# A change to a kernel

A Trainium2 kernel in Tile for eight cores. Each change is traced through the code before it is run; then its result is given, and at the end why.

## The inputs

From the reference program:

~~~python
D_MODEL = 1024
BATCH = 1
SEQ = 512
DEPTH = 1
HEAD_DIM = 64
N_DIFF_HEADS = 4
DIFF_V_DIM = 2 * HEAD_DIM
DIFF_QK_WIDTH = N_DIFF_HEADS * 2 * HEAD_DIM
DIFF_WIDTH = N_DIFF_HEADS * DIFF_V_DIM
N_FOX_HEADS = 8
FOX_WIDTH = N_FOX_HEADS * HEAD_DIM
MIX_WIDTH = DIFF_WIDTH + FOX_WIDTH
IN_PROJ_WIDTH = 2 * DIFF_QK_WIDTH + DIFF_WIDTH + 3 * FOX_WIDTH + N_FOX_HEADS
SPLIT_POINTS = (DIFF_QK_WIDTH, 2 * DIFF_QK_WIDTH, 2 * DIFF_QK_WIDTH + DIFF_WIDTH,
                2 * DIFF_QK_WIDTH + DIFF_WIDTH + FOX_WIDTH,
                2 * DIFF_QK_WIDTH + DIFF_WIDTH + 2 * FOX_WIDTH,
                2 * DIFF_QK_WIDTH + DIFF_WIDTH + 3 * FOX_WIDTH)
Q_BLOCK = 128
N_BUCKETS = 32
MAX_DISTANCE = 128
PEER_HEADS = 8
PEER_QUERY_DIM = 256
PEER_HALF_DIM = PEER_QUERY_DIM // 2
PEER_N_KEYS = 128
PEER_N_EXPERTS = PEER_N_KEYS * PEER_N_KEYS
PEER_TOPK = 16
PEER_CHUNK = 128
EPS = 1e-6
NEG_INF = -1e30
kernel_name = "hymba_diff_fox_peer_block"
def setup_float32(seed: int = 0) -> dict:
    key = jax.random.key(0)
    ks = jax.random.split(key, 24)
    D = D_MODEL
    nrm = lambda k, shape, s: jax.random.normal(k, shape, jnp.float32) * s
    gain = lambda k, shape: 1.0 + nrm(k, shape, 0.02)
    return {
        "x": nrm(ks[0], (BATCH, SEQ, D), 1.0),
        "c": nrm(ks[1], (BATCH, D), 1.0),
        "rel_bias": nrm(ks[2], (N_BUCKETS, N_DIFF_HEADS), 0.5),
        "w_ada": nrm(ks[3], (DEPTH, D, 6 * D), 0.5 * D ** -0.5),
        "b_ada": nrm(ks[4], (DEPTH, 6 * D), 0.02),
        "g_pre_mix": gain(ks[5], (DEPTH, D)),
        "g_post_mix": gain(ks[6], (DEPTH, D)),
        "w_in": nrm(ks[7], (DEPTH, D, IN_PROJ_WIDTH), D ** -0.5),
        "b_f": 1.0 + nrm(ks[8], (DEPTH, N_FOX_HEADS), 0.5),
        "lam_q1": nrm(ks[9], (DEPTH, HEAD_DIM), 0.1),
        "lam_k1": nrm(ks[10], (DEPTH, HEAD_DIM), 0.1),
        "lam_q2": nrm(ks[11], (DEPTH, HEAD_DIM), 0.1),
        "lam_k2": nrm(ks[12], (DEPTH, HEAD_DIM), 0.1),
        "g_subln": gain(ks[13], (DEPTH, DIFF_V_DIM)),
        "w_o": nrm(ks[14], (DEPTH, MIX_WIDTH, D), MIX_WIDTH ** -0.5),
        "g_pre_ffn": gain(ks[15], (DEPTH, D)),
        "g_post_ffn": gain(ks[16], (DEPTH, D)),
        "w_pq": nrm(ks[17], (DEPTH, D, PEER_HEADS * PEER_QUERY_DIM), D ** -0.5),
        "sub_keys": nrm(ks[18], (DEPTH, 2, PEER_N_KEYS, PEER_HALF_DIM), PEER_HALF_DIM ** -0.5),
        "peer_u": nrm(ks[19], (DEPTH, PEER_N_EXPERTS, D), D ** -0.5),
        "peer_v": nrm(ks[20], (DEPTH, PEER_N_EXPERTS, D), D ** -0.5),
    }
def setup_float32(seed=0):
    import zlib
    import numpy as np
    out = dict(_drawn_inputs(seed))
    spreads = {}
    factors = {'lam_q1': 3.218, 'lam_k1': 5.74, 'g_post_ffn': 8.0}
    for name, (base, spread) in spreads.items():
        noise = np.random.default_rng([zlib.crc32(name.encode()), seed]).standard_normal(out[name].shape)
        drawn = base * np.exp(spread * noise) if base else spread * noise
        out[name] = __import__('jax').numpy.asarray(drawn.astype(out[name].dtype))
    for name, factor in factors.items():
        out[name] = (out[name] * factor).astype(out[name].dtype)
    return out
def setup_inputs():
    return {k: jnp.asarray(v).astype(jnp.bfloat16) for k, v in setup_float32(0).items()}
~~~

## The kernel

This version passes the check below. Parts that the changes do not touch are left out, as marked.

~~~python
import math
import numpy as np
import concourse.bass as bass
from concourse import mybir
F32 = mybir.dt.float32
F32R = mybir.dt.float32r
BF = mybir.dt.bfloat16
U32 = mybir.dt.uint32
ALU = mybir.AluOpType
ACTF = mybir.ActivationFunctionType
AX = mybir.AxisListType
CORES = [list(range(8))]
EPS = 1e-6
NEG = -1e30
ALL8 = ("core_a", "core_b", "hbm")
def input_shard_spec():
    return {
        "w_ada": (None, ALL8, None),
        "c": (None, ALL8),
        "peer_u": (None, ALL8, None),
        "peer_v": (None, ALL8, None),
    }
def _bucket(dist):
    d = max(dist, 1)
    if dist < 16:
        return dist
    return min(31, 16 + int(math.log(d / 16.0) / math.log(8.0) * 16 + 1e-9))
def _constants():
    import ml_dtypes
# ... lines 30 to 34 left out
    iota = np.tile(np.arange(128), (128, 1))
    oh = np.zeros((33, 640), np.float32)
    for v in range(640):
        oh[_bucket(511 - v) if v <= 511 else 32, v] = 1.0
    bf = ml_dtypes.bfloat16
    return {
        "identF": ident,
        "blkF": blk,
        "identB": ident.astype(bf),
        "restB": np.concatenate([mask, iota, tri, ones], axis=1).astype(bf),
        "oh": oh.astype(bf),
    }
def kernel(tc, ins, outs):
    nc = tc.nc
    out = outs[0]
    pid = nc.partition_id()
    V, S, G, T, SP = nc.vector, nc.scalar, nc.gpsimd, nc.tensor, nc.sync
    cd = {k: nc.inline_tensor(v, name="const_" + k) for k, v in _constants().items()}
    with (
        tc.sbuf_pool(name="sb", bufs=1) as sb,
        tc.psum_pool(name="ps", bufs=1) as pp,
        tc.tile_pool(name="dr", bufs=1, space=bass.MemoryType.DRAM) as dr,
        tc.manual_schedule(),
    ):
        PSB = {"sp": 2, "tp": 2, "op": 1, "up": 1, "m1": 1, "m2": 1}
        def tile(shape, dt, name, tag="", bufs=None):
            if tag:
                return sb.tile(shape, dt, name=name, tag=tag, bufs=bufs)
            return sb.tile(shape, dt, name=name)
        def bank(name, tag, dt=F32):
            return pp.tile([128, 512 if dt == F32 else 1024], dt, name=name, tag=tag, bufs=PSB[tag])
        def exchange(dst, src, shared, **kw):
            with tc.collective(replica_groups=CORES, shared_outs=shared, sems=1) as cc:
                inc = cc.remote_dma_broadcast_einops(dst, src, remote_sem=cc.sems[0], **kw)
                cc.wait_inc(cc.sems[0], inc, acquire=shared)
        def rstd_of(dst, src, n):
            S.activation(dst, src, ACTF.Ln, bias=epsT[:], scale=1.0 / n)
            S.activation(dst, dst, ACTF.Exp, scale=-0.5)
        S.preload_act_table_set("natural_log_exp_and_others")
        cT = tile([128, 1], BF, "cT")
        SP.dma_start(out=cT[:], in_=ins["c"][0, :].unsqueeze(1))
        wada1 = tile([128, 2048], BF, "wada1", tag="e4")
        SP.dma_start(out=wada1[:], in_=ins["w_ada"][0, :, 0:2048])
        x_sb = tile([128, 4, 1024], BF, "x_sb", tag="x_sb")
        for tt in range(4):
            SP.dma_start(out=x_sb[:, tt, :], in_=ins["x"][0, tt * 128:(tt + 1) * 128, :])
        identTB = tile([128, 128], BF, "identTB")
        SP.dma_start(out=identTB[:], in_=cd["identB"][:, :])
        win = tile([128, 8, 450], BF, "win", tag="win")
        wsrc = ins["w_in"][0].rearrange("(k p) c -> p k c", p=128)
        p64 = pid * 64
        wcols = (
            (0, 1536 + p64, 64),
            (64, p64, 64),
            (128, 2048 + p64, 64),
            (192, 512 + p64, 64),
            (256, 2560 + p64, 64),
            (320, 1024 + (pid // 2) * 128, 128),
            (448, 3072 + pid, 1),
        )
        def load_win(n):
            dst, src, w = wcols[n]
            SP.dma_start(out=win[:, :, dst:dst + w], in_=wsrc[:, :, bass.ds(src, w)])
        ohT = tile([33, 640], BF, "ohT")
        rb = tile([33, 1], BF, "rb")
        vecs = tile([56, 128], BF, "vecs", tag="lj")
        SP.dma_start(out=ohT[:], in_=cd["oh"][:, :])
        SP.dma_start(out=rb[0:32, :], in_=ins["rel_bias"][:, bass.ds(pid // 2, 1)])
        SP.dma_start(out=vecs[0:8, :], in_=ins["g_pre_mix"][0, :].rearrange("(k p) -> k p", p=128))
        SP.dma_start(out=vecs[8:56, :], in_=ins["b_ada"][0, :].rearrange("(k p) -> k p", p=128))
        gate_d = dr.tile([4, 8], BF, name="gate_d")
        def hold(n, ap):
            SP.dma_start(out=gate_d[n:n + 1, :], in_=ap)
        identB, ohB = identTB[:], ohT[:]
        identT = tile([128, 128], F32, "identT")
        G.tensor_copy(identT[:], identB)
        identF = identT[:]
        epsT = tile([128, 1], F32, "epsT")
        V.memset(epsT[:], EPS)
        zrow = tile([1, 256], BF, "zrow")
        V.memset(zrow[:], 0.0)
        eT = tile([128, 32], F32, "eT")
        V.memset(eT[:], math.e)
        nhT = tile([128, 1], F32, "nhT")
        V.memset(nhT[:], -0.5)
        sg = tile([128, 4], F32, "sg")
        V.tensor_scalar(sg[:, 0:1], cT[:], -1.0, 80.0, ALU.mult, ALU.min)
        S.activation(sg[:, 1:2], sg[:, 0:1], ACTF.Exp)
        V.tensor_scalar(sg[:, 1:2], sg[:, 1:2], 1.0, None, ALU.add)
        V.reciprocal(sg[:, 2:3], sg[:, 1:2])
        V.tensor_tensor(sg[:, 3:4], sg[:, 2:3], cT[:], ALU.mult)
        shl = tile([128, 2], BF, "shl")
        V.tensor_copy(shl[:, 0:1], sg[:, 3:4])
        V.tensor_tensor(shl[:, 1:2], sg[:, 3:4], shl[:, 0:1], ALU.subtract)
        ssq = tile([128, 4], F32, "ssq")
        junk = tile([128, 1024], BF, "junk", tag="kT")
        junk2 = tile([128, 1024], BF, "junk2", tag="cumB")
        def stat(tt):
            if tt % 2 == 0:
                S.activation(junk[:], x_sb[:, tt, :], ACTF.Square, accum_out=ssq[:, tt:tt + 1])
            else:
                V.tensor_tensor_reduce(junk2[:], x_sb[:, tt, :], x_sb[:, tt, :], 1.0, 0.0, ALU.mult, ALU.add, ssq[:, tt:tt + 1])
        def mod_part(w, n, name):
            m_ps = bank(name + "ps", "m2")
            for j in range(n):
                T.matmul(m_ps[:, j * 2:j * 2 + 2], lhsT=w[:, j * 128:(j + 1) * 128], rhs=shl[:], start=True, stop=True)
            loc = tile([128, n], F32, name + "l")
            V.tensor_reduce(loc[:], m_ps[:, 0:2 * n].rearrange("p (j t) -> p j t", t=2), AX.X, ALU.add)
            every = tile([128, 8, n], F32, name + "a")
            exchange(every[:], loc[:], [every[:]], repeat="R p f -> S p R f")
            if n == 16:
                hold(3, loc[0:1, 0:4].bitcast(BF))
                for i in range(4):
                    load_win(i)
            return every
        mod1 = mod_part(wada1, 16, "mo1")
        wm_ps = bank("wm_ps", "op")
        for n in range(40):
            T.matmul(wm_ps[:, 0:128], lhsT=x_sb[:, 0, 0:128], rhs=x_sb[:, 0, 128:256], start=True, stop=True)
        for tt in range(3):
            stat(tt)
        ssq2 = tile([128, 2], F32, "ssq2")
        S.activation(junk[:, 0:512], x_sb[:, 3, 0:512], ACTF.Square, accum_out=ssq2[:, 0:1])
        V.tensor_tensor_reduce(
            junk2[:, 0:512], x_sb[:, 3, 512:1024], x_sb[:, 3, 512:1024], 1.0, 0.0, ALU.mult, ALU.add, ssq2[:, 1:2]
        )
        V.tensor_tensor(ssq[:, 3:4], ssq2[:, 0:1], ssq2[:, 1:2], ALU.add)
        rbB = tile([33, 128], BF, "rbB")
        V.memset(rbB[32:33, :], NEG)
        V.tensor_copy(rbB[0:32, :], rb[0:32, :].broadcast_to([32, 128]))
        rv = tile([128, 640], F32, "rv", tag="vS")
        rps = [bank("rp", "up"), bank("rp", "m1")]
        for n, (o, w) in enumerate(((0, 512), (512, 128))):
            T.matmul(rps[n][:, 0:w], lhsT=rbB[:], rhs=ohB[:, o:o + w], start=True, stop=True)
        vT_ps = bank("vT_ps", "m2", BF)
        T.transpose(vT_ps[:, 0:56], vecs[:], identB[0:56, 0:56])
        warm_ps = bank("warm", "op")
        for n in range(16):
            T.matmul(warm_ps[:, 0:128], lhsT=x_sb[:, 0, 0:128], rhs=x_sb[:, 0, 128:256], start=True, stop=True)
        rst = tile([128, 4], F32, "rst")
        rstd_of(rst[:], ssq[:], 1024)
        dg = tile([128, 4, 2, 128], BF, "dg", tag="kT")
        for tt in range(4):
            S.activation(dg[:, tt, 0, :], identB, ACTF.Copy, scale=rst[:, tt:tt + 1])
            V.scalar_tensor_tensor(dg[:, tt, 1, :], identB, rst[:, tt:tt + 1], dg[:, tt, 0, :], ALU.mult, ALU.subtract)
        vT = tile([128, 80], F32, "vT")
        V.tensor_copy(vT[:, 24:80], vT_ps[:, 0:56])
        gpost1, gpre2, gpost2, gpre1 = (vT[:, i * 8:i * 8 + 8] for i in range(4))
        for n, (o, w) in enumerate(((0, 512), (512, 128))):
            V.tensor_copy(rv[:, o:o + w], rps[n][:, 0:w])
        rv_d = dr.tile([128 * 640], F32, name="rv_d")
        SP.dma_start(out=rv_d[:].rearrange("(p w) -> p w", w=640), in_=rv[:])
        for n in range(4, 7):
            load_win(n)
        bfc = tile([128, 1], BF, "bfc")
        SP.dma_start(out=bfc[:], in_=ins["b_f"][0:1, bass.ds(pid, 1)].broadcast_to([128, 1]))
        hT = tile([128, 8, 512], F32R, "hT", tag="t16a")
        xtags = ("sp", "tp", "m2", "sp", "tp", "m1")
        xps = {}
        def xmat(k):
            xp = bank("xp", xtags[k % 6])
            xps[k] = xp
            for tt in range(4):
                for z in range(2):
                    T.matmul(
                        xp[:, tt * 128:(tt + 1) * 128],
                        lhsT=x_sb[:, tt, k * 128:(k + 1) * 128],
                        rhs=dg[:, tt, z, :],
                        start=z == 0,
                        stop=z == 1,
                    )
        def xevac(k):
            xp = xps[k]
            if k % 2 == 0:
                S.activation(hT[:, k, :], xp[:], ACTF.Identity, bias=sh1[:, k:k + 1], scale=a1[:, k:k + 1])
            else:
                V.tensor_scalar(hT[:, k, :], xp[:], a1[:, k:k + 1], sh1[:, k:k + 1], ALU.mult, ALU.add)
        for k in range(6):
            xmat(k)
        mod = tile([128, 48], F32, "mod")
        V.tensor_reduce(mod[:, 0:16], mod1[:].rearrange("p r j -> p j r"), AX.X, ALU.add)
        V.tensor_tensor(mod[:, 0:16], mod[:, 0:16], vT[:, 32:48], ALU.add)
        sh1, sc1, gt1, sh2, sc2, gt2 = (mod[:, i * 8:i * 8 + 8] for i in range(6))
        mv = tile([128, 4, 8], F32, "mv")
# ... lines 219 to 224 left out
        UT = tile([128, 8, 2048], BF, "UT")
        us = [tile([128, 4, 1024], BF, f"us{i}", tag=f"wq{i}") for i in range(4)]
        wpq = []
        def load_u(e):
            SP.dma_start(out=us[e // 4][:, e % 4, :], in_=ins["peer_u"][0, e * 128:(e + 1) * 128, :])
        ups = {}
        def flip(es, tags, w=0):
            for e, tag in zip(es, tags):
                up = bank("up", tag, BF)
                ups[e] = up
                for _ in range(w):
                    T.transpose(up[:, 0:128], identB, identB)
                for k in range(8):
                    T.transpose(up[:, k * 128:(k + 1) * 128], us[e // 4][:, e % 4, k * 128:(k + 1) * 128], identB)
        def unflip(es, engs):
            for e, eng in zip(es, engs):
                dst = UT[:, :, e * 128:(e + 1) * 128]
                src = ups[e][:].rearrange("p (k c) -> p k c", k=8)
                if eng == 0:
                    V.tensor_copy(dst, src)
                else:
                    S.activation(dst, src, ACTF.Copy)
        def load_wpq(i):
            wpq.append(tile([128, 2, 2048], BF, f"wpq{i}", tag=f"wq{i}"))
            for k in range(2):
                SP.dma_start(out=wpq[i][:, k, :], in_=ins["w_pq"][0, (i * 2 + k) * 128:(i * 2 + k + 1) * 128, :])
        Tz = tile([128, 512], F32, "Tz", tag="Tz")
        SP.dma_start(out=Tz[:], in_=rv_d[127:127 + 128 * 639].rearrange("(p w) -> p w", w=639)[:, 0:512])
        load_u(0)
        load_u(1)
        blkT = tile([128, 128], F32, "blkT")
        SP.dma_start(out=blkT[:], in_=cd["blkF"][:, :])
        restB = tile([128, 512], BF, "restB")
        SP.dma_start(out=restB[:], in_=cd["restB"][:, :])
        blkF = blkT[:]
        i2 = tile([128, 128, 16], BF, "i2", tag="e4")
        maskB, iotaB, triB, onesB = (restB[:, i * 128:(i + 1) * 128] for i in range(4))
        G.tensor_copy(i2[:], iotaB.unsqueeze(2).broadcast_to([128, 128, 16]))
        for e in range(2, 12):
            load_u(e)
        wada2 = tile([128, 4096], BF, "wada2", tag="h2a")
        for hf in range(2):
            SP.dma_start(
                out=wada2[:, hf * 2048:(hf + 1) * 2048], in_=ins["w_ada"][0, :, 2048 + hf * 2048:4096 + hf * 2048]
            )
        wod = tile([128, 4, 1024], BF, "wod", tag="x_sb")
        wof = tile([128, 8, 1024], BF, "wof", tag="wof")
        for h in range(4):
            SP.dma_start(out=wod[:, h, :], in_=ins["w_o"][0, h * 128:(h + 1) * 128, :])
        wof_q = [(f, hf) for f in range(0, 8, 2) for hf in range(2)]
        def load_wof():
            f, hf = wof_q.pop(0)
            SP.dma_start(
                out=wof[hf * 64:(hf + 1) * 64, f:f + 2, :],
                in_=ins["w_o"][0, 512 + f * 64:640 + f * 64, :].rearrange("(k p) c -> p k c", p=64),
            )
        lams = tile([128, 4, 64], BF, "lams")
        gsub = tile([128, 1], BF, "gsub")
        vecs2 = tile([24, 128], BF, "vecs2")
        xo = tile([64, 1024], BF, "xo")
        skr = tile([128, 2, 128], BF, "skr")
        for n, k in enumerate(("lam_q1", "lam_k1", "lam_q2", "lam_k2")):
            SP.dma_start(out=lams[:, n, :], in_=ins[k][0:1, :].broadcast_to([128, 64]))
            load_wof()
        SP.dma_start(out=gsub[:], in_=ins["g_subln"][0, :].unsqueeze(1))
        for n, k in enumerate(("g_post_mix", "g_pre_ffn", "g_post_ffn")):
            SP.dma_start(out=vecs2[n * 8:(n + 1) * 8, :], in_=ins[k][0, :].rearrange("(k p) -> k p", p=128))
            load_wof()
        for g in range(2):
            SP.dma_start(out=xo[g * 32:(g + 1) * 32, :], in_=ins["x"][0, bass.ds(g * 256 + pid * 32, 32), :])
        load_wof()
        SP.dma_start(out=skr[:], in_=ins["sub_keys"][0].rearrange("a n d -> n a d"))
        for k in range(8):
            xevac(k)
# ... lines 299 to 303 left out
        zf = tile([128, 8, 4], F32, "zf")
        for n, (dst, sc) in enumerate(((qT, 0.125), (kT, 1.0))):
            pj = bank("pj", "sp")
            for k in range(8):
# ... lines 308 to 311 left out
        def att_q(qt, kind):
            n = (qt + 1) * 128
            qs = slice(qt * 128, n)
            pb = slice(64, 128) if kind == 0 else slice(0, 64)
            sp = bank("sp", "sp")
            T.matmul(sp[:, 0:n], lhsT=qT[pb, qs], rhs=kT[pb, 0:n], start=True, stop=kind == 0)
            if kind == 1:
                T.matmul(sp[:, qs], lhsT=identB, rhs=maskB, start=False, stop=True)
            unit[qt, kind] = sp
# ... lines 321 to 333 left out
        def att_z(qt, kind):
            n = (qt + 1) * 128
            mx, pr = unit[qt, kind]
            V.reciprocal(mx[:, 3:4], mx[:, 2:3])
            dz = tile([128, 128], F32R, "dz", tag="dz", bufs=2)
            V.tensor_scalar(dz[:], identB, mx[:, 3:4], None, ALU.mult)
            unit[qt, kind] = [mx, pr, dz]
# ... lines 341 to 350 left out
        def att_c(qt, kind):
            n = (qt + 1) * 128
            tp, pt = unit[qt, kind]
            if kind == 0:
                V.tensor_copy(pt[:, 0:n], tp[:, 0:n])
            else:
                S.activation(pt[:, 0:n], tp[:, 0:n], ACTF.Copy)
        def att_v(qt, kind):
            tp, pt = unit[qt, kind]
            op = bank("op", "op")
            vo = 128 if kind == 0 else 0
            for kb in range(qt + 1):
                T.matmul(op[:, 0:128], lhsT=vS[:, kb, vo:vo + 128], rhs=pt[:, kb * 128:(kb + 1) * 128], start=kb == 0, stop=kb == qt)
            d0 = (qt % 2) * 4
            S.activation(
                os_[qt // 2][:, d0:d0 + 4, kind, :], op[:, 0:128].rearrange("p (a b) -> p a b", a=4), ACTF.Copy
            )
        h2a = tile([128, 2, 8, 8, 32], BF, "h2a", tag="h2a")
        x1 = tile([128, 8, 64], F32, "x1")
        def b8(v):
            return v.unsqueeze(2).broadcast_to([128, 8, 32])
        def bt(v):
            return v.unsqueeze(1).broadcast_to([128, 8, 32])
        def ssq8(src, name):
            sq = tile([128, 32, 8], F32, name, tag="sq8")
            S.activation(sq[:].rearrange("p t k -> p k t"), src, ACTF.Square)
            sr_ = tile([128, 32], F32R, name + "s", tag="s8", bufs=2)
            with nc.allow_low_precision("sums accumulate in float32"):
                V.tensor_reduce(sr_[:], sq[:], AX.X, ALU.add)
            p = bank(name + "p", "m1")
            T.matmul(p[:, 0:32], lhsT=onesR[:], rhs=sr_[:], start=True, stop=True)
            return p
        def rs8(p, name):
            r = tile([128, 32], F32, name + "r", tag="r8", bufs=2)
            rstd_of(r[:], p[:, 0:32], 1024)
            return r
        st = [dict(), dict()]
        def swap(g):
            orx = tile([128, 8, 2, 32], F32, "orx", tag="orx", bufs=2)
            st[g]["orx"] = orx
            exchange(
                orx[:].rearrange("p s k t -> p s (k t)"),
                os_[g][:].rearrange("p s k t -> p s (k t)"),
                [orx[:]],
                rearrange="R p S f -> S p R f",
            )
        def seg1a(g):
            orx = st[g]["orx"]
            odc = tile([128, 4, 32], F32, "odc", tag="odc", bufs=2)
            ov = orx[:].rearrange("p (h m) k t -> p h m k t", m=2)
            V.scalar_tensor_tensor(odc[:], ov[:, :, 1, 0, :], nlam[:], ov[:, :, 0, 0, :], ALU.mult, ALU.add)
            fhl = tile([128, 8, 32], BF, "fhl", tag="fhl", bufs=2)
            S.activation(fhl[:], orx[:, :, 1, :], ACTF.Copy)
            osq = tile([128, 128], F32R, "osq", tag="osq")
            S.activation(osq[:], odc[:].rearrange("p h t -> p (h t)"), ACTF.Square)
            V.tensor_tensor(fhl[64:128], orx[64:128, :, 1, :], fhl[64:128], ALU.subtract)
            oq_ps = bank("oq_ps", "up" if g == 0 else "op")
            T.matmul(oq_ps[:, 0:128], lhsT=onesR[:], rhs=osq[:], start=True, stop=True)
            st[g]["f"], st[g]["o"] = fhl, (odc, oq_ps)
        def seg1b(g):
            odc, oq_ps = st[g]["o"]
            ors = tile([128, 4, 32], F32, "ors", tag="ors")
            rstd_of(ors[:].rearrange("p h t -> p (h t)"), oq_ps[:, 0:128], 128)
            odn = tile([128, 4, 32], F32, "odn", tag="odn")
            V.scalar_tensor_tensor(odn[:], odc[:], g08[:], ors[:], ALU.mult, ALU.mult)
            dhl = tile([128, 2, 4, 32], BF, "dhl", tag="dhl", bufs=2)
            V.tensor_copy(dhl[:, 0], odn[:])
            V.tensor_tensor(dhl[:, 1], odn[:], dhl[:, 0], ALU.subtract)
            st[g]["d"] = dhl
        def seg2f(g):
            fhl = st[g]["f"]
            y_ps = bank("y_ps", "m2")
            st[g]["y"] = y_ps
            T.matmul(y_ps[:, 0:256], lhsT=zrow[:, 0:128], rhs=zrow[:], start=True, stop=False)
            for k in range(8):
                o = y_ps[:, k * 32:(k + 1) * 32]
                ks = slice(k * 128, (k + 1) * 128)
                for f in range(8):
                    T.matmul(o, lhsT=wof[:, f, ks], rhs=fhl[:, f, :], start=False, stop=False)
        def seg2d(g):
            dhl, y_ps = st[g]["d"], st[g]["y"]
            for k in range(8):
                o = y_ps[:, k * 32:(k + 1) * 32]
                ks = slice(k * 128, (k + 1) * 128)
                for h in range(4):
                    for z in range(2):
                        last = k == 7 and h == 3 and z == 1
                        T.matmul(o, lhsT=wod[:, h, ks], rhs=dhl[:, z, h, :], start=False, stop=last)
            st[g]["yv"] = y_ps[:, 0:256].rearrange("p (k t) -> p k t", k=8)
        def seg2b(g):
            yv = st[g]["yv"]
            st[g]["yp"] = ssq8(yv, "ysq")
            yt = tile([128, 8, 32], F32, "yt", tag="yt", bufs=2)
            V.tensor_tensor(yt[:], yv, b8(gg1), ALU.mult)
            st[g]["yt"] = yt
        def seg3a(g):
            yt = st[g]["yt"]
            yr = rs8(st[g]["yp"], "ysq")
            x1g = x1[:, :, g * 32:(g + 1) * 32]
            V.tensor_tensor(yt[:], yt[:], bt(yr[:]), ALU.mult)
            V.tensor_tensor(x1g, yt[:], xoT[:, :, g * 32:(g + 1) * 32], ALU.add)
            st[g]["xp"] = ssq8(x1g, "xsq")
            V.tensor_tensor(yt[:], x1g, b8(a2), ALU.mult)
        def seg4(g):
            h2 = st[g]["yt"]
            xr = rs8(st[g]["xp"], "xsq")
            V.tensor_tensor(h2[:], h2[:], bt(xr[:]), ALU.mult)
            hhl = tile([128, 2, 8, 32], BF, "hhl", tag="hhl", bufs=2)
            V.tensor_tensor(hhl[:, 0], h2[:], b8(sh2), ALU.add)
            exchange(
                h2a[:, g].rearrange("p r k t -> p r (k t)"),
                hhl[:, 0].rearrange("p k t -> p (k t)"),
                [h2a[:, g]],
                repeat="R p f -> S p R f",
            )
            V.tensor_tensor(h2[:], h2[:], b8(sh2), ALU.add)
            V.tensor_tensor(hhl[:, 1], h2[:], hhl[:, 0], ALU.subtract)
            st[g]["hhl"] = hhl
        def queries(g, b):
            hhl = st[g]["hhl"]
            if b == 0:
                st[g]["qhl"] = tile([128, 2, 16, 32], BF, "qhl", tag="qT" if g == 0 else "odc2")
            qhl = st[g]["qhl"]
            if True:
                qp = bank("qp", "up" if b == 0 else "m1")
                for m in range(8):
                    hp = b * 8 + m
# ... lines 478 to 489 left out
        def scores(g):
            qhl = st[g]["qhl"]
            sc_ps = bank("sc_ps", "tp")
            for h in range(8):
                hg, hh = divmod(h, 2)
                for p in range(2):
                    i = hh * 2 + p
                    for z in range(2):
                        T.matmul(
                            sc_ps[hg * 32:(hg + 1) * 32, i * 128:(i + 1) * 128],
                            lhsT=qhl[:, z, h * 2 + p, :],
                            rhs=skT[:, p, :],
                            start=z == 0,
                            stop=z == 1,
                            tile_position=(0, hg * 32),
                        )
            return sc_ps
        def route_a(sc_ps):
            sv = tile([128, 2, 2, 16], F32, "sv", tag="sv")
            si = tile([128, 2, 2, 16], U32, "si", tag="si")
            for hh in range(2):
                a = [sv[:, hh, p, 0:8] for p in range(2)]
                b = [sv[:, hh, p, 8:16] for p in range(2)]
                src = [sc_ps[:, (hh * 2 + p) * 128:(hh * 2 + p + 1) * 128] for p in range(2)]
                tmp = [tile([128, 128], F32, "tk", tag="tk", bufs=2) for p in range(2)]
                for p in range(2):
                    V.max(a[p], src[p])
                for p in range(2):
                    V.match_replace(tmp[p][:], a[p], src[p], NEG)
                for p in range(2):
                    V.max_index(si[:, hh, p, 0:8], a[p], src[p])
                for p in range(2):
                    V.max(b[p], tmp[p][:])
                for p in range(2):
                    V.max_index(si[:, hh, p, 8:16], b[p], tmp[p][:])
            sr = tile([128, 2, 2, 16, 16], BF, "sr", tag="sbf", bufs=2)
            for p in range(2):
                S.activation(sr[:, p], si[:, :, p, :].unsqueeze(3).broadcast_to([128, 2, 16, 16]), ACTF.Copy)
            return sv, si, sr
        def route_b(args):
            sv, si, sr = args
            cand = tile([128, 2, 112], F32, "cand", tag="cand")
            V.memset(cand[:, :, 64:112].rearrange("p h (b a) -> p h b a", b=3)[:, :, :, 0:4], NEG)
            V.tensor_tensor(
                cand[:, :, 0:64].rearrange("p h (a b) -> p h a b", a=4),
                sv[:, :, 0, 0:4].unsqueeze(3).broadcast_to([128, 2, 4, 16]),
                sv[:, :, 1, :].unsqueeze(2).broadcast_to([128, 2, 4, 16]),
                ALU.add,
            )
            V.tensor_tensor(
                cand[:, :, 64:112].rearrange("p h (b a) -> p h b a", b=3)[:, :, :, 4:16],
                sv[:, :, 0, 4:16].unsqueeze(2).broadcast_to([128, 2, 3, 12]),
                sv[:, :, 1, 0:3].unsqueeze(3).broadcast_to([128, 2, 3, 12]),
                ALU.add,
            )
            tv = tile([128, 2, 16], F32, "tv", tag="tv")
            pos = tile([128, 2, 16], U32, "pos", tag="pos")
            a = [tv[:, hh, 0:8] for hh in range(2)]
            b = [tv[:, hh, 8:16] for hh in range(2)]
            src = [cand[:, hh, :] for hh in range(2)]
            tmp = [tile([128, 128], F32, "tk", tag="tk", bufs=2)[:, 0:112] for hh in range(2)]
            for hh in range(2):
                V.max(a[hh], src[hh])
# ... lines 553 to 556 left out
            gx = tile([128, 2, 16], F32, "gx", tag="gx")
            V.tensor_tensor(gx[:], tv[:], tv[:, :, 0:1].broadcast_to([128, 2, 16]), ALU.subtract)
            G.tensor_tensor(gx[:].rearrange("p h k -> p (h k)"), eT[:], gx[:].rearrange("p h k -> p (h k)"), ALU.pow)
            for hh in range(2):
# ... lines 561 to 578 left out
            V.tensor_tensor(
                eq[:],
                ab[:].rearrange("q p (h k) -> q (p h) k", h=2).unsqueeze(2).broadcast_to([128, 4, 16, 16]),
                i2[:, 0:16, :].unsqueeze(1).broadcast_to([128, 4, 16, 16]),
                ALU.is_equal,
            )
            V.tensor_tensor(eq[:], eq[:], sr[:].rearrange("q p h c k -> q (p h) c k"), ALU.mult)
            with nc.allow_low_precision("small integers are exact in bf16"):
                for w in (8, 4, 2):
# ... lines 588 to 590 left out
                )
            return X3, gx, gz
        def turn(g, X3, js):
            x3_ps = bank("x3_ps", "op")
            for hg in range(4):
                r = slice(hg * 32, (hg + 1) * 32)
                for j in js:
                    T.matmul(
                        x3_ps[r, j * 32:(j + 1) * 32],
                        lhsT=X3[r, j, :],
                        rhs=identB[r, r],
                        start=True,
                        stop=True,
                        tile_position=(hg * 32, hg * 32),
                    )
            lo, hi = js[0] * 32, js[-1] * 32 + 32
            V.tensor_copy(xts[g][:].rearrange("p a t -> p (a t)")[:, lo:hi], x3_ps[:, lo:hi])
        xts = [tile([128, 3, 32], BF, "xt", tag="xt", bufs=2) for _ in range(2)]
        def route_c(g, args):
            turn(g, args[0], (0, 1))
        def route_g(g, args):
            X3, gx, gz = args
            V.tensor_reduce(gz[:, 0, :], gx[:], AX.X, ALU.add)
            V.reciprocal(gz[:, 1, :], gz[:, 0, :])
            V.tensor_tensor(
                X3[:, 2, :].rearrange("p (h k) -> p h k", h=2),
                gx[:],
                gz[:, 1, :].unsqueeze(2).broadcast_to([128, 2, 16]),
                ALU.mult,
            )
        Aall = tile([128, 2, 16, 8, 32], BF, "Aall", tag="t16a")
        aps = {}
        def expm(g, e2, mid=None):
            ap_ = bank("ap_", "sp")
            aps[g, e2] = ap_
            for j in range(2):
                e = e2 * 2 + j
                for k in range(8):
                    T.matmul(
                        ap_[:, j * 256:(j + 1) * 256].rearrange("p (r t) -> p r t", r=8),
                        lhsT=UT[:, k, e * 128:(e + 1) * 128],
                        rhs=h2a[:, g, :, k, :],
                        start=k == 0,
                        stop=k == 7,
                    )
                if mid and j == 0:
                    mid()
        def expe(g, e2):
            S.activation(
                Aall[:, g, e2 * 2:e2 * 2 + 2].rearrange("p e r t -> p (e r t)"), aps[g, e2][:], ACTF.Gelu_apprx_tanh
            )
        def experts(g, lo, hi):
            for e2 in range(lo, hi):
                expm(g, e2)
                expe(g, e2)
        QPt = tile([128, 4, 128, 16], BF, "QPt", tag="wof")
        GG = tile([128, 4, 8, 16, 16], BF, "GG", tag="t16b")
        def hot(p):
            xt = xts[p // 2]
            ts = slice((p % 2) * 16, (p % 2) * 16 + 16)
            for n in range(2):
                V.tensor_tensor(
                    QPt[:, (p % 2) * 2 + n], i2[:], xt[:, 1 - n, ts].unsqueeze(1).broadcast_to([128, 128, 16]), ALU.is_equal
                )
        def gmul(p):
            ts = slice((p % 2) * 16, (p % 2) * 16 + 16)
            P = QPt[:, (p % 2) * 2 + 1]
            V.tensor_tensor(P, P, xts[p // 2][:, 2, ts].unsqueeze(1).broadcast_to([128, 128, 16]), ALU.mult)
        def gates(p):
            xt = xts[p // 2]
            ts = slice((p % 2) * 16, (p % 2) * 16 + 16)
            Q, P = QPt[:, (p % 2) * 2], QPt[:, (p % 2) * 2 + 1]
            Gs, Gr = GG[:, p % 2], GG[:, 2 + p % 2]
            for t4 in range(4):
                gps = bank("gps", ("up", "op", "m1", "m2")[t4])
                for j in range(4):
                    t = t4 * 4 + j
                    T.matmul(gps[:, j * 128:(j + 1) * 128], lhsT=Q[:, :, t], rhs=P[:, :, t], start=True, stop=True)
                S.activation(
                    Gs[:, :, :, t4 * 4:t4 * 4 + 4].rearrange("p d i t -> p t (d i)"),
                    gps[:].rearrange("p (t c) -> p t c", t=4),
                    ACTF.Copy,
                )
            exchange(
                Gr.rearrange("p s i t -> p s (i t)"),
                Gs.rearrange("p s i t -> p s (i t)"),
                [Gr],
                rearrange="R p S f -> S p R f",
            )
        vv = []
        def load_v():
            for i in range(4):
                vv.append(tile([128, 4, 1024], BF, f"vv{i}", tag=f"wq{3 - i}"))
                for e in range(4):
                    SP.dma_start(out=vv[i][:, e, :], in_=ins["peer_v"][0, (i * 4 + e) * 128:(i * 4 + e + 1) * 128, :])
        Wt = tile([128, 2, 16, 8, 16], BF, "Wt", tag="x_sb")
        oall = tile([128, 4, 8, 128], BF, "oall", tag="win")
        def outv(p):
            half = out[0, (p // 2) * 256:(p // 2 + 1) * 256, :].rearrange("t d -> (t d)")
            return half.rearrange("(R pp q d) -> pp q R d", R=8, pp=2, q=128)[p % 2]
        x1r = tile([128, 4, 128], F32, "x1r", tag="cumB")
        ggr = tile([128, 128], F32, "ggr")
        def rows():
            tx = [tile([128, 2, 16, 8], F32, "tx", tag="yt", bufs=2) for t in range(2)]
            tg = tile([128, 16, 8], F32, "tg", tag="odn")
            for p in range(4):
                G.tensor_copy(tx[p // 2][:, p % 2], x1[:, :, p * 16:(p + 1) * 16].rearrange("p k t -> p t k"))
            G.tensor_copy(tg[:], gg2.unsqueeze(1).broadcast_to([128, 16, 8]))
            return tx, tg
        def rowt(tx, tg):
            xp1 = bank("xp1", "op")
            for p in range(4):
                T.transpose(xp1[:, p * 128:(p + 1) * 128], tx[p // 2][:, p % 2].rearrange("p t k -> p (t k)"), identF)
            S.activation(x1r[:].rearrange("p a d -> p (a d)"), xp1[:], ACTF.Copy)
            gp1 = bank("gp1", "m2")
            T.transpose(gp1[:, 0:128], tg[:].rearrange("p t k -> p (t k)"), identF)
            S.activation(ggr[:], gp1[:, 0:128], ACTF.Copy)
        def weigh(p, eng=V):
            ts = slice((p % 2) * 16, (p % 2) * 16 + 16)
            eng.tensor_tensor(
                Wt[:, p % 2], GG[:, 2 + p % 2].rearrange("p s i t -> p i s t"), Aall[:, p // 2, :, :, ts], ALU.mult
            )
        def values(p, hf, Y, mid=None, at=9):
            yp = bank("yp", "tp")
            for e in range(16):
                T.matmul(
                    yp[:],
                    lhsT=Wt[:, p % 2, e].rearrange("p s t -> p (s t)"),
                    rhs=vv[e // 4][:, e % 4, hf * 512:(hf + 1) * 512],
                    start=e == 0,
                    stop=e == 15,
                )
                if mid and e == at:
                    mid()
            S.activation(Y[:, hf * 512:(hf + 1) * 512], yp[:], ACTF.Copy)
        def reduce(p, Y):
            y2 = tile([128, 128], BF, "y2", tag="y2", bufs=2)
            with tc.collective(replica_groups=CORES, shared_outs=[y2[:]], shared_ins=[Y[:]], sems=1) as cc:
                inc = cc.remote_dma_broadcast_einops(
                    y2[:],
                    Y[:],
                    remote_sem=cc.sems[0],
                    reduce="R (S t) (q d) -> S (t q) d",
                    sizes={"q": 8},
                    op=ALU.add,
                )
                cc.wait_inc(cc.sems[0], inc, acquire=[y2[:]], acquire_for_writing=[Y[:]])
            return y2
        def finish(p, y2):
            fz = tile([128, 4], F32, "fz", tag="fz", bufs=2)
            jk = tile([128, 128], F32, "jk", tag="tk", bufs=2)
            S.activation(jk[:], y2[:], ACTF.Square, accum_out=fz[:, 0:1])
            f_ps = bank("f_ps", "m1")
            T.matmul(f_ps[:, 0:1], lhsT=blkF, rhs=fz[:, 0:1], start=True, stop=True)
            V.tensor_scalar(fz[:, 2:3], f_ps[:, 0:1], 1.0 / 1024, EPS, ALU.mult, ALU.add)
            G.tensor_tensor(fz[:, 1:2], fz[:, 2:3], nhT[:], ALU.pow)
            V.scalar_tensor_tensor(jk[:], y2[:], fz[:, 1:2], ggr[:], ALU.mult, ALU.mult)
            ob = tile([128, 128], BF, "ob", tag="ob", bufs=2)
            V.tensor_tensor(ob[:], jk[:], x1r[:, p, :], ALU.add)
            exchange(oall[:, p], ob[:], [oall[:, p]], repeat="R p f -> S p R f")
            SP.dma_start(out=outv(p), in_=oall[:, p])
        D, F = 0, 1
        units = [(0, D), (1, D), (2, D), (0, F), (1, F), (3, D), (2, F), (3, F)]
        def att_p(tt):
            pv = bank("pv", ("tp", "tp", "m2", "op")[tt])
            for k in range(8):
                T.matmul(pv[:, 0:194], lhsT=hT[:, k, tt * 128:(tt + 1) * 128], rhs=wR[:, k, 256:450], start=k == 0, stop=k == 7)
            V.tensor_scalar(zf[:, 0, tt:tt + 1], pv[:, 192:193], bfc[:], None, ALU.add)
            S.activation(
                vS[:, tt, 0:128].rearrange("p (a b) -> p a b", a=2),
                pv[:, 0:64].unsqueeze(1).broadcast_to([128, 2, 64]),
                ACTF.Copy,
            )
            V.tensor_copy(vS[:, tt, 128:256], pv[:, 64:192])
# ... lines 765 to 778 left out
        att_m(*units[2])
        flip((0, 1), ("up", "m1"), 4)
        att_z(*units[1])
        att_t(*units[1])
# ... lines 783 to 792 left out
        V.tensor_tensor(lhl[:, 1], lfe[:], lhl[:, 0], ALU.subtract)
        cm_ps = bank("cm_ps", "m2")
        T.matmul(cm_ps[:], lhsT=zrow[:, 0:128], rhs=zrow[:, 0:128].unsqueeze(1).broadcast_to([1, 4, 128]), start=True, stop=False)
        for i in range(4):
            o = cm_ps[:, i * 128:(i + 1) * 128]
            for z in range(2):
                if i:
                    T.matmul(o, lhsT=lhl[:, z, 4 + i:5 + i].broadcast_to([128, 128]), rhs=onesB, start=False, stop=False)
                T.matmul(o, lhsT=lhl[:, z, i:i + 1].broadcast_to([128, 128]), rhs=triB, start=False, stop=i == 3 and z == 1)
        cumB = tile([128, 512], F32, "cumB", tag="cumB")
        S.activation(cumB[:], cm_ps[:], ACTF.Copy)
        unflip((0,), (0,))
        att_v(*units[0])
        for u in range(3, 10):
            if u < 7:
                att_q(*units[u + 1])
            pair = (2 * u - 4, 2 * u - 3)
            if u < 8:
                flip(pair, ("up", "m1"), 2 if u < 4 else 1)
            if u < 8:
                att_m(*units[u])
            if u < 9:
                att_z(*units[u - 1])
                att_t(*units[u - 1])
            att_c(*units[u - 2])
            if u < 8:
                unflip(pair, (0, 1))
            if u == 9:
                seg1a(0)
            att_v(*units[u - 2])
            if u == 5:
                lsum = tile([128, 2], F32, "lsum")
                lj = tile([128, 64], F32, "lj", tag="lj")
                for n in range(2):
                    V.tensor_tensor_reduce(lj[:], lams[:, 2 * n, :], lams[:, 2 * n + 1, :], 1.0, 0.0, ALU.mult, ALU.add, lsum[:, n:n + 1])
                S.activation(lsum[:], lsum[:], ACTF.Exp)
                nlam = tile([128, 1], F32, "nlam")
                lam0 = 0.8 - 0.6 * math.exp(-0.3 * 0)
                V.tensor_tensor(nlam[:], lsum[:, 1:2], lsum[:, 0:1], ALU.subtract)
                V.tensor_scalar(nlam[:], nlam[:], -lam0, None, ALU.add)
                g08 = tile([128, 1], F32, "g08")
                V.tensor_scalar(g08[:], gsub[:], 1.0 - lam0, None, ALU.mult)
                onesR = tile([128, 128], F32R, "onesR")
                V.tensor_copy(onesR[:], onesB)
            if u == 6:
                swap(0)
            if u == 8:
                mod2 = mod_part(wada2, 32, "mo2")
                hold(2, st[0]["orx"][0:1, 0, 0, 0:4].bitcast(BF))
                for e in range(12, 16):
                    load_u(e)
                xoT = tile([128, 8, 64], F32, "xoT")
                xo_ps = bank("xo_ps", "m1")
                for k in range(8):
                    T.matmul(xo_ps[:, k * 64:(k + 1) * 64], lhsT=xo[:, k * 128:(k + 1) * 128], rhs=identB[0:64, 0:64], start=True, stop=True)
                V.tensor_copy(xoT[:].rearrange("p k t -> p (k t)"), xo_ps[:])
                skT = tile([128, 2, 128], BF, "skT")
                sk_ps = bank("sk_ps", "m2", BF)
                for a in range(2):
                    T.transpose(sk_ps[:, a * 128:(a + 1) * 128], skr[:, a, :], identB)
                T.transpose(sk_ps[:, 256:280], vecs2[:], identB[0:24, 0:24])
                V.tensor_copy(vT[:, 0:24], sk_ps[:, 256:280])
                V.tensor_copy(skT[:].rearrange("p a n -> p (a n)"), sk_ps[:, 0:256])
        swap(1)
        seg1b(0)
        seg2f(0)
        seg2d(0)
        V.tensor_reduce(mod[:, 16:48], mod2[:].rearrange("p r j -> p j r"), AX.X, ALU.add)
        V.tensor_tensor(mod[:, 16:48], mod[:, 16:48], vT[:, 48:80], ALU.add)
        V.tensor_tensor(gg1, gt1, gpost1, ALU.mult)
        V.scalar_tensor_tensor(a2, sc2, 1.0, gpre2, ALU.add, ALU.mult)
        V.tensor_tensor(gg2, gt2, gpost2, ALU.mult)
        hold(0, st[1]["orx"][0:1, 0, 0, 0:4].bitcast(BF))
        load_wpq(0)
        load_wpq(1)
        seg1a(1)
        seg2b(0)
        seg1b(1)
        seg2f(1)
        seg3a(0)
        seg2d(1)
        seg4(0)
        hold(1, h2a[0:1, 0, 0, 0, 0:8])
        load_wpq(2)
        flip((12, 13), ("up", "op"))
        flip((14, 15), ("tp", "tp"))
        load_wpq(3)
        seg2b(1)
        expm(0, 0)
        seg3a(1)
        expm(0, 1)
        seg4(1)
        expe(0, 0)
        expe(0, 1)
        unflip((12, 13), (0, 1))
        unflip((14, 15), (0, 0))
        experts(0, 2, 4)
        queries(0, 0)
        queries(0, 1)
        queries(1, 0)
        sc0 = scores(0)
        queries(1, 1)
        tx = rows()
        load_v()
        experts(0, 4, 5)
        sc1 = scores(1)
        rowt(*tx)
        r0 = route_a(sc0)
        r0 = route_b(r0)
        experts(0, 5, 8)
        experts(1, 0, 1)
        expm(1, 1, lambda: route_c(0, r0))
        expe(1, 1)
        route_g(0, r0)
        hot(0)
        expm(1, 2, lambda: turn(0, r0[0], (2,)))
        expe(1, 2)
        gmul(0)
        expm(1, 3)
        expe(1, 3)
        gates(0)
        hot(1)
        gmul(1)
        experts(1, 4, 5)
        r1 = route_a(sc1)
        expm(1, 5, lambda: gates(1))
        expe(1, 5)
        weigh(0)
        r1 = route_b(r1)
        experts(1, 6, 8)
        y2s = {}
        def vstage(p):
            Y = tile([128, 1024], BF, "Y", tag="kT" if p % 2 == 0 else "Tz")
            fin = (lambda: finish(p - 1, y2s[p - 1])) if p else None
            if p == 0:
                values(0, 0, Y, lambda: route_c(1, r1), 7)
                route_g(1, r1)
                hot(2)
                values(0, 1, Y, lambda: turn(1, r1[0], (2,)), 5)
                gmul(2)
                weigh(1)
                gates(2)
                hot(3)
                gmul(3)
            else:
                values(p, 0, Y, (lambda: gates(3)) if p == 1 else None)
                weigh(p + 1) if p < 3 else None
                values(p, 1, Y, lambda: finish(p - 1, y2s[p - 1]))
            y2s[p] = reduce(p, Y)
        for p in range(4):
            vstage(p)
        finish(3, y2s[3])
~~~

## The check

Each version is built for the chip and then run in the instruction-level simulator with its race detector on. The run must end, and the outputs must be finite and agree with the reference within bounds. A version can fail by a data race, a semaphore race, a deadlock, NaN or inf, wrong values, a read of memory that it has not written, or a refusal by the build. The simulator fills memory that was never written with NaN and refuses most reads of bytes that still belong to an earlier tile. Tile gives a tile its slot at its first write; tiles of one tag take their slots in the order in which the code first writes them, while other ready work may be reordered; a deadlock over slots is found when the kernel is built.

## Change 1, to the kernel above

~~~diff
--- before.py
+++ after.py
@@ -102,9 +102,10 @@
         SP.dma_start(out=rb[0:32, :], in_=ins["rel_bias"][:, bass.ds(pid // 2, 1)])
         SP.dma_start(out=vecs[0:8, :], in_=ins["g_pre_mix"][0, :].rearrange("(k p) -> k p", p=128))
         SP.dma_start(out=vecs[8:56, :], in_=ins["b_ada"][0, :].rearrange("(k p) -> k p", p=128))
-        gate_d = dr.tile([4, 8], BF, name="gate_d")
+        gate_f = dr.tile([4, 4], F32, name="gate_f")
+        gate_b = dr.tile([1, 4], BF, name="gate_b")
         def hold(n, ap):
-            SP.dma_start(out=gate_d[n:n + 1, :], in_=ap)
+            SP.dma_start(out=gate_b[:, :] if n == 1 else gate_f[n:n + 1, :], in_=ap)
         identB, ohB = identTB[:], ohT[:]
         identT = tile([128, 128], F32, "identT")
         G.tensor_copy(identT[:], identB)
@@ -143,13 +144,13 @@
             every = tile([128, 8, n], F32, name + "a")
             exchange(every[:], loc[:], [every[:]], repeat="R p f -> S p R f")
             if n == 16:
-                hold(3, loc[0:1, 0:4].bitcast(BF))
+                hold(3, loc[0:1, 0:4])
                 for i in range(4):
                     load_win(i)
             return every
         mod1 = mod_part(wada1, 16, "mo1")
         wm_ps = bank("wm_ps", "op")
-        for n in range(40):
+        for n in range(30):
             T.matmul(wm_ps[:, 0:128], lhsT=x_sb[:, 0, 0:128], rhs=x_sb[:, 0, 128:256], start=True, stop=True)
         for tt in range(3):
             stat(tt)
@@ -168,8 +169,16 @@
             T.matmul(rps[n][:, 0:w], lhsT=rbB[:], rhs=ohB[:, o:o + w], start=True, stop=True)
         vT_ps = bank("vT_ps", "m2", BF)
         T.transpose(vT_ps[:, 0:56], vecs[:], identB[0:56, 0:56])
+        for n, (o, w) in enumerate(((0, 512), (512, 128))):
+            V.tensor_copy(rv[:, o:o + w], rps[n][:, 0:w])
+        rv_d = dr.tile([128 * 640], F32, name="rv_d")
+        SP.dma_start(out=rv_d[:].rearrange("(p w) -> p w", w=640), in_=rv[:])
+        for n in range(4, 7):
+            load_win(n)
+        bfc = tile([128, 1], BF, "bfc")
+        SP.dma_start(out=bfc[:], in_=ins["b_f"][0:1, bass.ds(pid, 1)].broadcast_to([128, 1]))
         warm_ps = bank("warm", "op")
-        for n in range(16):
+        for n in range(24):
             T.matmul(warm_ps[:, 0:128], lhsT=x_sb[:, 0, 0:128], rhs=x_sb[:, 0, 128:256], start=True, stop=True)
         rst = tile([128, 4], F32, "rst")
         rstd_of(rst[:], ssq[:], 1024)
@@ -180,14 +189,6 @@
         vT = tile([128, 80], F32, "vT")
         V.tensor_copy(vT[:, 24:80], vT_ps[:, 0:56])
         gpost1, gpre2, gpost2, gpre1 = (vT[:, i * 8:i * 8 + 8] for i in range(4))
-        for n, (o, w) in enumerate(((0, 512), (512, 128))):
-            V.tensor_copy(rv[:, o:o + w], rps[n][:, 0:w])
-        rv_d = dr.tile([128 * 640], F32, name="rv_d")
-        SP.dma_start(out=rv_d[:].rearrange("(p w) -> p w", w=640), in_=rv[:])
-        for n in range(4, 7):
-            load_win(n)
-        bfc = tile([128, 1], BF, "bfc")
-        SP.dma_start(out=bfc[:], in_=ins["b_f"][0:1, bass.ds(pid, 1)].broadcast_to([128, 1]))
         hT = tile([128, 8, 512], F32R, "hT", tag="t16a")
         xtags = ("sp", "tp", "m2", "sp", "tp", "m1")
         xps = {}
@@ -523,9 +524,11 @@
                 for p in range(2):
                     V.max_index(si[:, hh, p, 8:16], b[p], tmp[p][:])
             sr = tile([128, 2, 2, 16, 16], BF, "sr", tag="sbf", bufs=2)
+            return sv, si, sr
+        def route_s(args):
+            sv, si, sr = args
             for p in range(2):
                 S.activation(sr[:, p], si[:, :, p, :].unsqueeze(3).broadcast_to([128, 2, 16, 16]), ACTF.Copy)
-            return sv, si, sr
         def route_b(args):
             sv, si, sr = args
             cand = tile([128, 2, 112], F32, "cand", tag="cand")
@@ -817,10 +820,10 @@
             att_c(*units[u - 2])
             if u < 8:
                 unflip(pair, (0, 1))
-            if u == 9:
-                seg1a(0)
             att_v(*units[u - 2])
-            if u == 5:
+            if u == 6:
+                swap(0)
+            if u == 7:
                 lsum = tile([128, 2], F32, "lsum")
                 lj = tile([128, 64], F32, "lj", tag="lj")
                 for n in range(2):
@@ -834,35 +837,34 @@
                 V.tensor_scalar(g08[:], gsub[:], 1.0 - lam0, None, ALU.mult)
                 onesR = tile([128, 128], F32R, "onesR")
                 V.tensor_copy(onesR[:], onesB)
-            if u == 6:
-                swap(0)
             if u == 8:
                 mod2 = mod_part(wada2, 32, "mo2")
-                hold(2, st[0]["orx"][0:1, 0, 0, 0:4].bitcast(BF))
+                hold(2, st[0]["orx"][0:1, 0, 0, 0:4])
                 for e in range(12, 16):
                     load_u(e)
-                xoT = tile([128, 8, 64], F32, "xoT")
-                xo_ps = bank("xo_ps", "m1")
-                for k in range(8):
-                    T.matmul(xo_ps[:, k * 64:(k + 1) * 64], lhsT=xo[:, k * 128:(k + 1) * 128], rhs=identB[0:64, 0:64], start=True, stop=True)
-                V.tensor_copy(xoT[:].rearrange("p k t -> p (k t)"), xo_ps[:])
-                skT = tile([128, 2, 128], BF, "skT")
-                sk_ps = bank("sk_ps", "m2", BF)
-                for a in range(2):
-                    T.transpose(sk_ps[:, a * 128:(a + 1) * 128], skr[:, a, :], identB)
-                T.transpose(sk_ps[:, 256:280], vecs2[:], identB[0:24, 0:24])
-                V.tensor_copy(vT[:, 0:24], sk_ps[:, 256:280])
-                V.tensor_copy(skT[:].rearrange("p a n -> p (a n)"), sk_ps[:, 0:256])
         swap(1)
+        seg1a(0)
         seg1b(0)
         seg2f(0)
+        xoT = tile([128, 8, 64], F32, "xoT")
+        xo_ps = bank("xo_ps", "m1")
+        for k in range(8):
+            T.matmul(xo_ps[:, k * 64:(k + 1) * 64], lhsT=xo[:, k * 128:(k + 1) * 128], rhs=identB[0:64, 0:64], start=True, stop=True)
+        V.tensor_copy(xoT[:].rearrange("p k t -> p (k t)"), xo_ps[:])
+        skT = tile([128, 2, 128], BF, "skT")
+        sk_ps = bank("sk_ps", "op", BF)
+        for a in range(2):
+            T.transpose(sk_ps[:, a * 128:(a + 1) * 128], skr[:, a, :], identB)
+        T.transpose(sk_ps[:, 256:280], vecs2[:], identB[0:24, 0:24])
+        V.tensor_copy(vT[:, 0:24], sk_ps[:, 256:280])
+        V.tensor_copy(skT[:].rearrange("p a n -> p (a n)"), sk_ps[:, 0:256])
         seg2d(0)
         V.tensor_reduce(mod[:, 16:48], mod2[:].rearrange("p r j -> p j r"), AX.X, ALU.add)
         V.tensor_tensor(mod[:, 16:48], mod[:, 16:48], vT[:, 48:80], ALU.add)
         V.tensor_tensor(gg1, gt1, gpost1, ALU.mult)
         V.scalar_tensor_tensor(a2, sc2, 1.0, gpre2, ALU.add, ALU.mult)
         V.tensor_tensor(gg2, gt2, gpost2, ALU.mult)
-        hold(0, st[1]["orx"][0:1, 0, 0, 0:4].bitcast(BF))
+        hold(0, st[1]["orx"][0:1, 0, 0, 0:4])
         load_wpq(0)
         load_wpq(1)
         seg1a(1)
@@ -872,14 +874,14 @@
         seg3a(0)
         seg2d(1)
         seg4(0)
-        hold(1, h2a[0:1, 0, 0, 0, 0:8])
+        hold(1, h2a[0:1, 0, 0, 0, 0:4])
         load_wpq(2)
         flip((12, 13), ("up", "op"))
-        flip((14, 15), ("tp", "tp"))
-        load_wpq(3)
         seg2b(1)
         expm(0, 0)
         seg3a(1)
+        flip((14, 15), ("tp", "tp"))
+        load_wpq(3)
         expm(0, 1)
         seg4(1)
         expe(0, 0)
@@ -898,6 +900,7 @@
         sc1 = scores(1)
         rowt(*tx)
         r0 = route_a(sc0)
+        route_s(r0)
         r0 = route_b(r0)
         experts(0, 5, 8)
         experts(1, 0, 1)
@@ -915,8 +918,9 @@
         gmul(1)
         experts(1, 4, 5)
         r1 = route_a(sc1)
-        expm(1, 5, lambda: gates(1))
-        expe(1, 5)
+        gates(1)
+        experts(1, 5, 6)
+        route_s(r1)
         weigh(0)
         r1 = route_b(r1)
         experts(1, 6, 8)
@@ -925,7 +929,7 @@
             Y = tile([128, 1024], BF, "Y", tag="kT" if p % 2 == 0 else "Tz")
             fin = (lambda: finish(p - 1, y2s[p - 1])) if p else None
             if p == 0:
-                values(0, 0, Y, lambda: route_c(1, r1), 7)
+                values(0, 0, Y, lambda: route_c(1, r1), 9)
                 route_g(1, r1)
                 hot(2)
                 values(0, 1, Y, lambda: turn(1, r1[0], (2,)), 5)
@@ -937,7 +941,7 @@
             else:
                 values(p, 0, Y, (lambda: gates(3)) if p == 1 else None)
                 weigh(p + 1) if p < 3 else None
-                values(p, 1, Y, lambda: finish(p - 1, y2s[p - 1]))
+                values(p, 1, Y, lambda: finish(p - 1, y2s[p - 1]), 5)
             y2s[p] = reduce(p, Y)
         for p in range(4):
             vstage(p)
~~~

### Trace

1. Hunks in diff order.
- `gate_d` [4,8] BF becomes `gate_f` [4,4] F32 and `gate_b` [1,4] BF in DRAM; `hold` picks one by `n`.
- `hold(3, loc[0:1, 0:4])` loses its bitcast; the `wm_ps` loop goes 40 to 30 (bank op).
- The `rv` copies, the `rv_d` store, `load_win(4..6)` and `bfc` move ahead of `warm_ps`/`rst`/`dg`/`vT`; the warm loop goes 16 to 24.
- `route_a` loses its two ScalarE copies into `sr` (tag sbf); `route_s` holds them.
- `seg1a(0)` moves from u == 9 to after `swap(1)`; the lsum/nlam/g08/onesR block moves from u == 5 to u == 7; `swap(0)` stays at u == 6.
- `hold(2)` and `hold(0)` lose bitcasts; the xoT/skT block moves from u == 8 to between `seg2f(0)` and `seg2d(0)`, and `sk_ps` goes from m2 to op.
- `hold(1)` takes 4 elements; `flip((14, 15))` and `load_wpq(3)` move after `seg3a(1)`.
- `route_s(r0)` and `route_s(r1)` calls are added; `gates(1)` moves from inside `expm(1, 5)` to before it.
- `route_c(1)` moves from e = 7 to 9; `finish(p-1)` moves from e = 9 to 5.

2. Gate tiles. Does any hold cast or mismatch a shape? n = 3: `loc` is F32 [128,16], slice [1,4], into `gate_f[3:4, :]`, [1,4] F32. n = 2 and n = 0: `orx` is F32 [128,8,2,32], so `[0:1, 0, 0, 0:4]` is [1,4] F32. n = 1: `h2a` is BF and `[0:1, 0, 0, 0, 0:4]` is [1,4] BF, into `gate_b[:, :]`. The Trainium skill says a casting DMA must come from GpSimd; all four here keep their dtype, so SP is legal. Row 1 of `gate_f` is never written, and no line reads either tile. The rows are disjoint. Closed.

3. `rv` earlier. The writers of `rps[0]` (up) and `rps[1]` (m1) are the two matmuls just above, and their inputs `rbB` and `ohB` are made earlier. VectorE now copies `rv` before the `dg` and `vT` work. Could VectorE wait on PE work that waits on VectorE? PE reaches `rps` after the 30 `wm_ps` matmuls, which need only `x_sb`; `rps` needs `rbB`, written before by VectorE. No cycle. SP then waits for `rv`, stores `rv_d`, and loads win columns 256 to 449. Nothing ahead of that in SP depends on `rst`. `Tz` still reads `rv_d` after its store, as a tracked tile. m1 is released by the copy before `xmat(5)` takes it; `vT_ps` in m2 is read by the `vT` copy before `xmat(2)`'s matmuls take m2. `rv_d`, `bfc` and `win` keep their names. `vecs` is read by the transpose, so tag lj is free by u == 7.

4. Loop counts 30 and 24. `wm_ps` and `warm_ps` write [128,128] with start and stop set, from loaded `x_sb`, and nobody reads them. Only timing changes.

5. lsum block at u == 7. Who reads `nlam`, `g08`, `onesR` between u == 5 and u == 7? The readers are `seg1a` (nlam, onesR), `seg1b` (g08) and `ssq8` (onesR). The first call of any of them is now `seg1a(0)` after the loop. The att functions also run before u == 5, so in the passing code they could not use those names. At u == 6 `swap(0)` needs `os_[0]`: units with qt 0 and 1 are indices 0, 1, 3, 4, and `att_v(units[4])` runs at u == 6 just before. Closed.

6. `seg1a(0)` after `swap(1)`. It reads `st[0]["orx"]`, filled at u == 6. `orx` has bufs=2, so `swap(1)` takes the other slot and cannot wait on `seg1a(0)`. Its bank up was last used by flip pair (10, 11) at u == 7, evacuated by `unflip(pair, (0, 1))` in the same trip. fhl, odc and osq are first written for g = 0 and then g = 1, as before. Tag osq has one buffer: its g = 0 reader is the `oq_ps` matmul, ahead of `seg1a(1)` on PE. In a chain: S writes osq, PE oq_ps, S ors, V odn/dhl, PE seg2d. The fhl needed by `seg2f(0)` is complete from S and V before that. No loop.

7. xoT/skT with `y_ps` open. `seg2f(0)` opens an accumulation in m2 with `start=True, stop=False` on zrow, and `seg2d(0)` continues it. Does an inserted matmul clear its bits? The Trainium skill states that a first matmul clears only the 2 KiB bank holding its output, in the quadrants written. `xo_ps` is m1 and `sk_ps` is op, each one 2 KiB bank (512 F32 or 1024 BF). With `sk_ps` on m2, the old tag, the single m2 slot would have been held by `y_ps`; the diff's move to op avoids that. So m2 stays untouched and the partial sum survives.

8. Slots op and m1 around that. op order: `att_v(units[7])` evacuated by S at u == 9; `sk_ps`; `oq_ps` of `seg1a(1)`; flip 13. `sk_ps` is released by the two VectorE copies, which precede `seg1a(1)`'s work and depend only on transposes ahead of `seg2d(0)`. m1: `xo_ps` is copied out before `ysq` of `seg2b(0)`. Three transposes fill columns 0 to 279 of `sk_ps`; the copies read 0 to 279 on partitions 0 to 127, each written: `vecs2` [24,128] gives [128,24]. 2-byte transposes of even length, with unit step and a start on a 4-byte boundary as here, land in whole words.

9. First readers after the move. `vT[:, 0:24]` is first read as `gpost1` in `V.tensor_tensor(gg1, ...)`, below the moved copy. `xoT` is first read in `seg3a(0)`, `skT` in `scores(0)`. `mod[:, 16:48]` uses `vT[:, 48:80]`, written long before. Closed by `V.tensor_copy(vT[:, 0:24], sk_ps[:, 256:280])` standing above `seg2d(0)`.

10. `flip((14, 15))` later. `us[3]` holds e = 12..15, tag wq3. `load_wpq(3)` takes wq3 and comes after both flips in the code, so its write waits for the last reader. Is SP stuck? It waits for PE: flips 14/15, behind `expm(0, 0)` (h2a of group 0, UT blocks 0 and 1) and behind the `xsq` matmul of `seg3a(1)` (VectorE). None waits for `wpq[3]`, which only `queries` needs, later. Flips 12/13 hold up and op until `unflip`; in between only m1 (ysq, xsq), sp (two expm), and tp twice (bufs 2) are taken. `unflip((14, 15))` still follows, and `expm(0, 7)`, which reads UT blocks 14 and 15, is later still. Even if the exchange of `seg4(1)` rides SP, nothing in the wait on SP depends on it.

11. `route_s`. `sr` is obtained in `route_a` but first written in `route_s`. For r0 the call sits where the code was. For r1, `gates(1)` and `experts(1, 5, 6)` come between; they use GG, PSUM and Aall, not tag sbf, so the order of first writes in sbf is unchanged. `sr` is written before `route_b(r1)` multiplies by it. `si` is written in full by `max_index` in `route_a`; both 0:8 and 8:16 per (hh, p). With sv/si at one buffer, group 1's writes wait for `route_s(r0)`, earlier on ScalarE. Part of `route_b` is left out, but the tuple it receives is the same.

12. `gates(1)` before `expm(1, 5)`. Its Q and P come from `hot(1)` and `gmul(1)`, ahead of `route_a(sc1)` on VectorE. Banks up, op, m1, m2 are freed by the ScalarE copies of `gates(0)`. ScalarE then runs `expe(1, 5)` and `route_s(r1)`; the latter waits for VectorE's `route_a(sc1)`, which needs `sc1`, computed earlier. `expm(1, 6)` and `(1, 7)` need sp slots freed by `expe(1, 4)` and `(1, 5)`, both ahead of or independent of `route_s`. No cycle. `weigh(0)` reads GG[:, 2], filled by `gates(0)`, not by `gates(1)`.

13. The `mid` positions. p = 0: `turn` on op at e = 9 of 16 needs X3 of `route_b(r1)`, queued before. p ≥ 1: `finish(p-1)` at e = 5 needs `y2s[p-1]`, whose reduce is issued at the end of the previous `vstage`, on every core in the same order. For p = 1, `gates(3)` in half 0 takes m1 before `f_ps` in half 1, the same order. The yp group sits in a tp bank, so `f_ps` in m1 clears nothing of it. The `Square` on ScalarE precedes the half-1 copy of `yp`, and nothing it needs lies after.

14. Weighing. No step left a missing write, a bank clash, a slot cycle or a bad operand. No SBUF tile is added. The riskiest new access is `sk_ps` and `xo_ps` inside the open `y_ps` group, closed by `sk_ps = bank("sk_ps", "op", BF)`. Remaining doubt lies in left-out lines and scheduling on the collectives. The forecast is a pass.

Verdict before the run: it passes the check (chance of passing: 90 in 100).

### Result

The version passed the check.

## Why change 1 passed

A near version deadlocked:

~~~text
concourse.bass_interp.DeadlockException: Deadlock detected!
Tile sk_ps_1019 (needed by I-1020, InstMatmult from kernel.py::854) is waiting for a slot of tag 'm2' of pool 'ps' (bufs=1); all of that tag's slots are held by y_ps_941.
If the tiles on a line above must be live at the same time, raise bufs= for their tag or give some of them another tag.
Core 0, ins I-1021, InstMatmult from kernel.py::854 deadlocked waiting for instruction I-1020, InstMatmult from kernel.py::854 to start in instruction I-1021
Core 0, ins I-1022, InstMatmult from kernel.py::855 deadlocked waiting for instruction I-1020, InstMatmult from kernel.py::854 to start in instruction I-1022
[cut]
~~~

From that version to this one (the hunks that bear on the fault; 13 others are left out):

~~~diff
--- before.py
+++ after.py
@@ -850,5 +853,5 @@
         V.tensor_copy(xoT[:].rearrange("p k t -> p (k t)"), xo_ps[:])
         skT = tile([128, 2, 128], BF, "skT")
-        sk_ps = bank("sk_ps", "m2", BF)
+        sk_ps = bank("sk_ps", "op", BF)
         for a in range(2):
             T.transpose(sk_ps[:, a * 128:(a + 1) * 128], skr[:, a, :], identB)
~~~

The place most easily broken is the moved xoT/skT block, which now runs while `y_ps` is open. `seg2f(0)` first writes `y_ps` in tag m2, and `PSB` gives m2 one slot. `seg2d(0)` still adds to `y_ps`, and the last readers come in `seg2b(0)`, so the slot stays held throughout the block.

The line that keeps it right is `sk_ps = bank("sk_ps", "op", BF)`. The near version has `bank("sk_ps", "m2", BF)` at the same place. Its message names exactly this: `sk_ps_1019`, needed by I-1020, waits for tag 'm2', "all of that tag's slots are held by y_ps_941". The transposes stand ahead of `seg2d(0)` on TensorE, and `y_ps` cannot be released until `seg2d(0)` has run, so the wait closes on itself. I-1021 and I-1022 are queued behind I-1020. The rule, one live tile per slot, comes from the message and the code.

Tag op is free there: its previous tile, from `att_v(*units[7])`, is copied out by ScalarE, and the two copies out of `sk_ps` precede `oq_ps` of `seg1a(1)`. In the kernel before the change `sk_ps` also sat in m2, but in the u == 8 branch, before `y_ps` was first written; that placement protected it.

On a chip. No chip run of this version is shown, and a pass in the simulator leaves that open.

The trace in hindsight. Steps 7 and 8 decided it: step 7 names the m2 slot held by `y_ps` and the move to op, which is what the near version's message shows, and step 8 clears op.

One step is false. Step 3 says SP will "load win columns 256 to 449"; `load_win(4)` to `load_win(6)` cover 256 to 319, 320 to 447 and 448, so the range is 256 to 448. The finding does not depend on it.

Step 5 leans on left-out attention lines, and step 11 on the left-out part of `route_b`. The pass settles, for the simulator, the closing doubt about left-out lines and the collectives.

To carry over. When a block that takes a PSUM bank is moved between two parts of an open accumulation, check whether its tag's only slot is held by that accumulator, and whether the matmuls that must finish before its release are queued behind the block on TensorE.
